# A change to a kernel

A Trainium2 kernel in raw Bass. Each change is traced through the code before it is run; then its result is given, and at the end why.

## The inputs

From the reference program:

~~~python
D_MODEL = 2048
BATCH = 1
SEQ = 256
DEPTH = 1
POOL_WINDOWS = (2, 4, 8, 16)
POOL_GROUPS = 4
POOL_GROUP_DIM = D_MODEL // 16
POOL_WIDTH = POOL_GROUPS * POOL_GROUP_DIM
GDN_HEAD_DIM = 128
GDN_HEADS = (3 * D_MODEL // 8) // GDN_HEAD_DIM
GDN_WIDTH = GDN_HEADS * GDN_HEAD_DIM
GDN_CONV = 4
GDN_CHUNK = 64
LRU_BLOCK_DIM = 128
LRU_WIDTH = D_MODEL - POOL_WIDTH - GDN_WIDTH
LRU_BLOCKS = LRU_WIDTH // LRU_BLOCK_DIM
LRU_CONV = 4
LRU_C = 8.0
IN_SIZES = (POOL_WIDTH, GDN_WIDTH, GDN_WIDTH, GDN_WIDTH, GDN_WIDTH, GDN_HEADS, GDN_HEADS, LRU_WIDTH, LRU_WIDTH)
IN_COLS = POOL_WIDTH + 4 * GDN_WIDTH + 2 * GDN_HEADS + 2 * LRU_WIDTH
D_FF = 3 * D_MODEL
FFN_CONV = 3
EPS = 1e-6
DEPTH_2 = 2
CHUNK = 64
Q_BLOCK = 128
N_BRANCH = 3
BRANCH_WIDTH = D_MODEL // 2
A_NOPE = 128
A_ROPE = 64
A_V = 128
A_HEADS = BRANCH_WIDTH // A_V
A_Q_RANK = D_MODEL // 4
A_KV_RANK = D_MODEL // 8
A_ROPE_THETA = 10000.0
B_DK = 64
B_DV = 128
B_HEADS = BRANCH_WIDTH // B_DV
B_ROT = B_DK // 4
def setup_inputs(seed=0):
    out = dict(first_inputs(seed))
    for name, value in second_inputs(seed + 1).items():
        if name != "x":
            out[name + "_2"] = value
    return out
def setup_inputs(seed=0):
    import zlib
    import numpy as np
    out = dict(_drawn_inputs(seed))
    spreads = {}
    factors = {'norm1_w': 3.225,
     'pool_b': 8.0,
     'gdn_norm_w': 5.776,
     'lru_conv_b': 2.809,
     'lru_ba': 8.0,
     'lru_bx': 8.0,
     'norm2_w': 3.378,
     'g_pre_2': 4.1,
     'a_g_cq_2': 8.0,
     'a_g_ckv_2': 8.0,
     'a_g_q_2': 8.0,
     'a_g_k_2': 8.0,
     'b_g_q_2': 8.0,
     'b_g_k_2': 8.0,
     'b_g_sub_2': 8.0,
     'c_g_q_2': 8.0,
     'c_g_k_2': 8.0,
     'c_rel_bias_2': 4.687}
    for name, (base, spread) in spreads.items():
        noise = np.random.default_rng([zlib.crc32(name.encode()), seed]).standard_normal(out[name].shape)
        drawn = base * np.exp(spread * noise) if base else spread * noise
        out[name] = jnp.asarray(drawn.astype(out[name].dtype))
    for name, factor in factors.items():
        out[name] = (out[name] * factor).astype(out[name].dtype)
    return out
~~~

## The kernel

This version passes the check below. Parts that the changes do not touch are left out, as marked.

~~~python
from contextlib import ExitStack
import concourse.bass as bass
import numpy as np
from concourse import mybir
F32 = mybir.dt.float32
F32R = mybir.dt.float32r
ALU = mybir.AluOpType
ACT = mybir.ActivationFunctionType
LN_EXP = "natural_log_exp_and_others"
GELU_TANH = "gelu_apprx_tanh_and_others"
SIGMOID = "sigmoid_and_others"
P = 128
# ... lines 13 to 17 left out
UNIT = KT * P
NEG = -1e30
POOL_WINDOWS = (2, 4, 8, 16)
GH = 6
# ... lines 22 to 28 left out
AB_COLS = (KT - 1) * 2 * GH + P
NL = 2
NH = 8
B_GDN, B_POOL, B_LRU, B_WOUT, B_FFN = 0, 6, 7, 10, 14
# ... lines 33 to 36 left out
for _name, _n in (("norm1", KT), ("norm2", KT), ("final", KT), ("gdn_conv", GH * 3 * 4), ("gdn_norm", 1),
                  ("lru_conv", LB * 4), ("lru_cb", LB), ("lru_ba", LB), ("lru_bx", LB), ("lru_lam", LB),
                  ("pool_b", 4), ("pool_scale", 4), ("ffn_conv", FT * 3), ("dt_bias", 2 * GH), ("a_log", 2 * GH), ("pre0", KT)):
# ... lines 40 to 72 left out
def shared_constants():
    t = np.arange(P)
    return np.concatenate([np.eye(P, dtype=np.float32), np.ones((P, P), np.float32),
# ... lines 76 to 80 left out
def build_program(nc, t, out):
    with ExitStack() as ctx:
        S = Semaphores(nc)
# ... lines 84 to 86 left out
        def at_least(eng, name, value):
            if isinstance(value, int) and value <= 0:
                return
            eng.wait_ge(S[name], value)
# ... lines 91 to 98 left out
        ident, ones, ones64 = shared[:, 0:P], shared[:, P:2 * P], shared[:, 2 * P:3 * P]
# ... lines 100 to 103 left out
        bank = [ctx.enter_context(nc.psum_tensor(f"bank{i}", [P, 512], F32)) for i in range(2)]
# ... lines 105 to 118 left out
        def split_hi_part(act, n, b, k, cols=UNIT):
            at_least(act, f"raw_full{b}", 16 * n + 16)
            at_least(act, "unit_done", 4 * n + b - 1)
            c = parts(cols)[k]
            act.activation(w_hi[:, b % 2, c], raw[:, b, c], ACT.Copy).then_inc(S["hi_done"], 1)
        def split_lo_part(dve, n, b, k, cols=UNIT):
            c = parts(cols)[k]
            dve.wait_ge(S["hi_done"], 8 * n + 2 * b + k + 1)
            dve.tensor_tensor(w_lo[:, b % 2, c], raw[:, b, c], w_hi[:, b % 2, c].bitcast(F32),
                              ALU.subtract).then_inc(S["lo_done"], 1)
        def split_lo(dve, n, b, cols=UNIT):
            for k in range(2):
                split_lo_part(dve, n, b, k, cols)
# ... lines 132 to 192 left out
        def sum_squares(pe, j, width=SEQ):
            pe.wait_ge(S["tile_acc"], (KT - 1) * (j + 1))
            pe.matmul(m[0][:, 0:width], ones, tn[:, 0, 0:width], start=True, stop=False)
# ... lines 196 to 198 left out
            pe.matmul(m[0][:, 0:width], ones, sqx[:, 1, 0:width], start=False, stop=True).then_inc(S["sum_mm"], 1)
# ... lines 200 to 209 left out
def first_block(nc, t, ctx, S, g):
    sb, at_least, first_tiles = g["sb"], g["at_least"], g["first_tiles"]
    load_unit, split_hi, split_hi_part, split_lo, split_lo_part, unit, unit_tiles, of = (
        g[k] for k in ("load_unit", "split_hi", "split_hi_part", "split_lo", "split_lo_part", "unit", "unit_tiles", "of"))
    x, h, ident, ones, eps = (g[k] for k in ("x", "h", "ident", "ones", "eps"))
    bank, m, shared, mixed = g["bank"], g["m"], g["shared"], g["mixed"]
# ... lines 216 to 219 left out
    with ExitStack() as scope:
# ... lines 221 to 233 left out
        beta, gate_g, gcum, bexpg, egd = (buf(n, [2, GH]) for n in ("beta", "gate_g", "gcum", "bexpg", "egd"))
        na = buf("na", 2 * GH)
        ab_sb = buf("ab_sb", [2, 2 * GH])
# ... lines 237 to 240 left out
        sq = buf("sq", [2, SEQ])
        w_ab = sq[:, :, :].rearrange("p k s -> p (k s)")[:, 0:AB_COLS]
        rs = buf("rs", [2, SEQ])
        q_t, k_t, expg, qdec = (buf(n, SEQ) for n in ("q_t", "k_t", "expg", "qdec"))
        kcols = buf("kcols", [6, P])
        gb = buf("gb", [4, P])
        dec = buf("dec", SEQ)
# ... lines 248 to 251 left out
        xm = buf("xm", [5, 2, P])
# ... lines 253 to 257 left out
        state = buf("state", P)
# ... lines 259 to 272 left out
        la, lt, lh = sig[:, 2:4, :], sq, rs
# ... lines 274 to 277 left out
        pd, py = sig, pre
# ... lines 279 to 301 left out
        def _(pool):
            pool.memset(eps[:, :], EPS).then_inc(S["eps_set"], 1)
            pool.memset(vn[:, :, :], 0.0).then_inc(S["vn_zero"], 1)
            pool.memset(xm[:, :, :, :], 0.0).then_inc(S["xm_zero"], 1)
# ... lines 306 to 310 left out
            for c in range(2, 8):
                pool.wait_ge(S["norm_sq"], c + 1)
                pool.wait_ge(S["norm_add"], c)
                pool.tensor_tensor(acc, acc, sqx[:, c % 2, :], ALU.add).then_inc(S["norm_add"], 1)
            pool.wait_ge(S["norm_add"], 8)
            pool.wait_ge(S["norm_mm"], 1)
            pool.dma_start(pool_w, t["pool_w"]).then_inc(S["pool_w_in"], 16)
            pool.dma_start(pcnt, t["pool_counts"]).then_inc(S["pool_c_in"], 16)
            def silu(i, k):
                pool.wait_ge(S["silu_r"], 4 * i + k + 1)
                pool.tensor_tensor(pre[:, k, :] if k < 3 else zs[:, :], pre[:, k, :], sig[:, k, :], ALU.mult).then_inc(S["silu"], 1)
            def gate_head(j):
                pool.wait_ge(S["silu"], 4 * j + 4)
                pool.wait_ge(S["oy"], j + 1)
                pool.tensor_tensor(oy[:, :], oy[:, :], zs[:, :], ALU.mult).then_inc(S["oz"], 1)
# ... lines 326 to 334 stand in the diff
            def gate_weights(i):
                at_least(pool, "gate_mm", 2 * i)
                pool.dma_start(gw[:, :, :, :], t["gw"][i, :, :, :, :]).then_inc(S["gw_in"], 16)
            def gated_input(i):
                pool.wait_ge(S["lru_g"], i + 1)
                pool.tensor_tensor(lg[i][:, :, 1, :], lg[i][:, :, 1, :], conv_of[i][:, :, :], ALU.mult).then_inc(S["lru_b"], 1)
            gate_weights(0)
            gate_weights(1)
            gated_input(0)
            gate_weights(2)
            gated_input(1)
            gated_input(2)
            add_squares(pool, 0)
            add_squares(pool, 1, 2 * SEQ)
        @block.scalar
        def _(act):
# ... lines 351 to 364 left out
                act.activation(ab_hi[:, :], w_ab, ACT.Copy).then_inc(S["ab_hi"], 1)
                act.wait_ge(S["norm_mm"], 1)
                act.activation(rn[:, :], m[0][:, 0:SEQ], ACT.Ln, bias=eps[:, 0:1], scale=1.0 / D).then_inc(S["norm_r"], 1)
                act.wait_ge(S["norm_r"], 1)
                act.activation(rn[:, :], rn[:, :], ACT.Exp, scale=-0.5).then_inc(S["norm_r"], 1)
            def sigmoid(i, b):
                act.wait_ge(S["silu_1p"], 4 * i + b + 1)
                act.activation(sig[:, b, :], sig[:, b, :], ACT.Ln).then_inc(S["silu_ln"], 1)
                act.wait_ge(S["silu_ln"], 4 * i + b + 1)
                act.activation(sig[:, b, :], sig[:, b, :], ACT.Exp, scale=-1.0).then_inc(S["silu_r"], 1)
            def take(i, b):
                act.wait_ge(S["u_done"], 4 * i + b + 1)
                at_least(act, ("k_normed", "k_normed", "kv_tr")[b], i)
                act.activation(pre[:, b, :], sig[:, b, :], ACT.Copy,
                               scale=vec("gdn_conv", i * 12 + 4 * b + 3)).then_inc(S["tap0"], 1)
# ... lines 380 to 397 stand in the diff
                        take(i, 0)
                        split_hi(act, i, 2)
                        activate(i, 0)
                        take(i, 1)
                        split_hi(act, i, 3)
                    elif k == 2:
# ... lines 404 to 419 stand in the diff
                    split_hi(act, B_POOL, 2)
                    split_hi(act, B_POOL, 3)
                elif k == 2:
                    split_hi(act, B_POOL + 1, 0)
            def norm_factor(j):
                act.wait_ge(S["qk_ss"], j + 1)
                act.activation(rs[:, :, :], m[0][:, :].rearrange("p (k s) -> p k s", k=2), ACT.Ln,
                               bias=eps[:, 0:1]).then_inc(S["qk_ln"], 1)
                act.wait_ge(S["qk_ln"], j + 1)
                act.activation(rs[:, :, :], rs[:, :, :], ACT.Exp, scale=-0.5).then_inc(S["qk_rs"], 1)
# ... lines 430 to 439 stand in the diff
                    for p in range(2):
                        act.activation(kcols[:, 2 * k + p, :], m[1][:, (src + p) * P:(src + p + 1) * P], ACT.Copy,
                                       scale=col[:, p, bass.ds(j, 1)]).then_inc(S["kcols"], 1)
                side(1)
                act.wait_ge(S["wu"], j + 1)
                act.activation(wu[:, :, :, :], m[1][:, :].rearrange("p (a k s) -> p a k s", a=2, k=2), ACT.Copy).then_inc(S["wu_sb"], 1)
# ... lines 446 to 463 stand in the diff
                if b == 0:
                    first_factor()
                take(0, b)
                activate(0, b)
                if b == 1:
                    split_hi(act, 0, 3)
                    act.wait_ge(S["sp_abs"], 1)
                    act.activation(sp_e[:, :], sp_t[:, :], ACT.Exp).then_inc(S["sp_e"], 1)
                    act.activation(beta[:, :, :], ab_sb[:, :, GH:2 * GH],
                                   ACT.Exp, scale=-1.0).then_inc(S["beta_e"], 1)
# ... lines 474 to 486 stand in the diff
            def gate_exponentials(i):
                if i > 0:
                    act.preload_act_table_set(LN_EXP)
                if i == 1:
                    act.wait_ge(S["mix_lo"], GH + 4)
                at_least(act, "lru_h", 2 * i - 2)
                for s in range(2):
                    act.wait_ge(S["gate_mm"], 2 * i + s + 1)
                    for k in range(2):
                        act.activation(lg[i][:, s, k, :], m[s][:, k * SEQ:(k + 1) * SEQ], ACT.Exp, scale=-1.0,
                                       bias=neg_b[:, bass.ds(k * LB + 2 * i + s, 1)]).then_inc(S["lru_ge"], 1)
            def decays(i):
                act.wait_ge(S["lru_g1"], i + 1)
                act.activation(lg[i], lg[i], ACT.Ln).then_inc(S["lru_gln"], 1)
                act.wait_ge(S["lru_gln"], i + 1)
                act.activation(lg[i], lg[i], ACT.Exp, scale=-1.0).then_inc(S["lru_g"], 1)
                act.wait_ge(S["lru_scales"], 2)
                act.wait_ge(S["lru_g"], i + 1)
                at_least(act, "lru_h", 2 * i)
                for s in range(2):
                    act.activation(la[:, s, :], lg[i][:, s, 0, :], ACT.Exp,
                                   scale=decay_cols[:, 2 * i + s:2 * i + s + 1]).then_inc(S["lru_a"], 1)
# ... lines 509 to 530 left out
            def blocks(i):
# ... lines 532 to 548 left out
                decays(i)
# ... lines 550 to 612 left out
        def _(dve):
# ... lines 614 to 620 left out
            def take(i, b):
# ... lines 622 to 624 left out
                at_least(dve, "silu", 4 * i if b == 3 else 4 * i + b - 3)
                scaled(dve, pre[:, 3, :] if b == 3 else sig[:, b, :], bank[b % 2]).then_inc(S["u_done"], 1)
            def tap(i, b, d):
                if d == 1:
                    dve.wait_ge(S["tap0"], 3 * i + b + 1)
                else:
                    dve.wait_ge(S["conv"], 9 * i + 3 * b + d - 1)
                dve.scalar_tensor_tensor(pre[:, b, d:], sig[:, b, 0:SEQ - d], vec("gdn_conv", i * 12 + 4 * b + 3 - d),
                                         pre[:, b, d:], ALU.mult, ALU.add).then_inc(S["conv"], 1)
            def one_plus(i, b):
                dve.wait_ge(S["silu_e"], 4 * i + b + 1)
                dve.tensor_scalar(sig[:, b, :], sig[:, b, :], 1e18, 1.0, ALU.min, ALU.add).then_inc(S["silu_1p"], 1)
            def gate_columns(j):
                at_least(dve, "grow", j)
                for p in range(2):
                    dve.tensor_scalar(gb[:, p, :], ones, gate_g[:, p, bass.ds(j, 1)], None, ALU.mult).then_inc(S["gb"], 1)
                    dve.tensor_scalar(gb[:, 2 + p, :], ones, beta[:, p, bass.ds(j, 1)], None, ALU.mult).then_inc(S["gb"], 1)
            def head_side(i):
# ... lines 643 to 649 stand in the diff
                        take(i, 0)
                    elif k == 2:
                        tap(i, 0, 1)
                    elif k == 3:
                        tap(i, 0, 2)
                        split_lo_part(dve, i, 2, 0)
                    elif k == 4:
                        tap(i, 0, 3)
                        split_lo_part(dve, i, 2, 1)
                    elif k == 5:
                        take(i, 1)
                        one_plus(i, 0)
                    elif k == 6:
                        tap(i, 1, 1)
                    elif k == 7:
                        tap(i, 1, 2)
# ... lines 666 to 671 stand in the diff
                        gate_columns(i)
                        take(i, 2)
                    elif k == 10:
                        tap(i, 2, 1)
                    elif k == 11:
                        tap(i, 2, 2)
                        tap(i, 2, 3)
                    elif k == 12:
                        split_lo(dve, i + 1, 0)
                    elif k == 13:
# ... lines 682 to 687 stand in the diff
                dve.wait_ge(S["unit_done"], 4 * B_POOL + b + 1)
                at_least(dve, "pool_d", b)
                scaled(dve, pu[:, PADW:], bank[b % 2]).then_inc(S["pool_u"], 1)
            def window_sum(b):
                w = POOL_WINDOWS[b]
                dve.wait_ge(S["pool_u"], b + 1)
                src, at, k = pu[:, :], 1, 0
                while at < w:
                    dst = pv[:, k % 2, :]
                    ins = dve.tensor_tensor(dst[:, PADW:], src[:, PADW:], src[:, PADW - at:PADW + SEQ - at], ALU.add)
                    ins.then_inc(S["pool_s"], 1)
                    pool_steps[0] += 1
                    dve.wait_ge(S["pool_s"], pool_steps[0])
                    src, at, k = dst, 2 * at, k + 1
                dve.tensor_tensor(pd[:, b, :], src[:, PADW:], pcnt[:, b, :], ALU.mult).then_inc(S["pool_m"], 1)
                dve.wait_ge(S["pool_m"], b + 1)
                dve.tensor_tensor(pd[:, b, :], pd[:, b, :], pu[:, PADW:], ALU.subtract).then_inc(S["pool_d"], 1)
# ... lines 705 to 711 stand in the diff
                    dve.wait_ge(S["pool_c_in"], 16)
                elif k == 2:
                    take_pool(0)
                elif k in (3, 4):
                    split_lo_part(dve, B_POOL, 2, k - 3)
                elif k == 5:
# ... lines 718 to 725 stand in the diff
                    take_pool(2)
                elif k == 12:
                    split_lo(dve, B_POOL + 1, 0)
                elif k == 13:
                    window_sum(2)
                elif k == 14:
                    take_pool(3)
                    window_sum(3)
            def qk_normed(j):
                dve.wait_ge(S["qk_rs"], j + 1)
                dve.scalar_tensor_tensor(q_t[:, :], pre[:, 0, :], float(P) ** -0.5, rs[:, 0, :], ALU.mult, ALU.mult).then_inc(S["q_normed"], 1)
# ... lines 737 to 755 stand in the diff
                dve.tensor_tensor(aa[:, :, :, :].rearrange(flat), m[3][:, :], dd[:, :, :, :].rearrange(flat),
                                  ALU.mult).then_inc(S["aa"], 1)
                dve.wait_ge(S["aa"], j + 1)
                dve.tensor_tensor(tu[:, 1, :, :], aa[:, 0, :, :], next_row.unsqueeze(1).broadcast_to([P, 2, P]),
                                  ALU.mult).then_inc(S["a1"], 1)
                dve.wait_ge(S["a1"], j + 1)
                dve.tensor_tensor(tu[:, 1, :, :], ident.unsqueeze(1).broadcast_to([P, 2, P]), tu[:, 1, :, :],
                                  ALU.subtract).then_inc(S["u1"], 1)
                dve.wait_ge(S["u1"], j + 1)
                turned()
                dve.wait_ge(S["expg"], j + 1)
                dve.tensor_tensor(qdec[:, :], q_t[:, :], expg[:, :], ALU.mult).then_inc(S["qdec"], 1)
                side("split")
                side(1)
                for lev in range(5):
                    k = 5 * j + lev
                    dve.wait_ge(S["lx"], k + 1)
                    b = 2 << lev
                    dve.tensor_tensor(low_blocks(xm[:, lev, :, :].rearrange("p k s -> p (k s)"), b),
                                      m[0][:, 0:P].rearrange("p (g c) -> p g c", c=b),
                                      level[lev].rearrange("p (g c) -> p g c", c=b), ALU.mult).then_inc(S["xm"], 1)
                    side(2 + lev)
# ... lines 778 to 781 left out
                    if lev < 4:
                        dve.wait_ge(S["tu"], k + 1)
                        turned()
                side(7)
                dve.wait_ge(S["wu_sb"], j + 1)
                for n in range(4):
                    r = slice(64 * (n % 2), 64 * (n % 2) + 64)
                    if n == 0:
                        dve.tensor_copy(vn[r, 0, :], wu[r, 1, 0, :]).then_inc(S["vn"], 1)
                    else:
                        dve.wait_ge(S["ws"], 3 * j + n)
                        dve.tensor_tensor(vn[r, n % 2, :], wu[r, 1, n // 2, :], m[2][r, 0:P], ALU.subtract).then_inc(S["vn"], 1)
                    side(8 + n)
                    if n < 3:
                        dve.wait_ge(S["ds"], 3 * j + n + 1)
                        if n == 0:
                            dve.tensor_copy(state[:, :], m[5][:, 0:P]).then_inc(S["state"], 1)
# ... lines 799 to 811 stand in the diff
                                  mixed[:, bass.ds(MIX_GDN + j, 1), 0:SEQ].bitcast(F32), ALU.subtract).then_inc(S["mix_lo"], 1)
                side(14)
            step = [0]
            def chain(ins):
                step[0] += 1
                ins.then_inc(S["gate_step"], 1)
                dve.wait_ge(S["gate_step"], step[0])
            def gate_logs():
                dve.wait_ge(S["ab_tok"], 1)
                chain(dve.tensor_copy(ab_sb[:, :, :].rearrange("p k c -> p (k c)"), m[1][:, 0:24]))
                chain(dve.tensor_tensor(sp_x[:, 0:12].rearrange("p (k c) -> p k c", k=2), ab_sb[:, :, 0:GH],
                                        vec("dt_bias").rearrange("p (k c) -> p k c", k=2), ALU.add))
                chain(dve.tensor_scalar(sp_x[:, 12:18], vec("lru_lam"), -1.0, None, ALU.mult))
                chain(dve.tensor_scalar(sp_r[:, :], sp_x[:, :], -1.0, None, ALU.mult))
                dve.tensor_tensor(sp_t[:, :], sp_x[:, :], sp_r[:, :], ALU.min).then_inc(S["sp_abs"], 1)
# ... lines 827 to 843 left out
            for b in range(3):
# ... lines 845 to 853 left out
                if b == 1:
                    dve.wait_ge(S["ab_mm"], 1)
                    dve.tensor_tensor(oy[0:2 * GH, :], m[1][0:2 * GH, 0:SEQ], rn[0:2 * GH, :], ALU.mult).then_inc(S["ab_rows"], 1)
                    split_lo(dve, 0, 3)
                    gate_logs()
            split_lo_part(dve, 1, 0, 0)
# ... lines 860 to 863 left out
            dve.wait_ge(S["gate_g"], 1)
            gate_columns(0)
            split_lo_part(dve, 1, 0, 1)
            take(0, 3)
            dve.wait_ge(S["gate_sums"], 1)
            dve.tensor_copy(sums[:, :], m[1][:, 32:60]).then_inc(S["sums_sb"], 1)
            qk_normed(0)
            dve.wait_ge(S["sums_sb"], 1)
            chain(dve.tensor_copy(gcum[:, :, :].rearrange("p k c -> p (k c)"), sums[:, 0:12]))
            dve.tensor_tensor(egd[:, :, :].rearrange("p k c -> p (k c)"), sums[:, 16:28],
                              gcum[:, :, :].rearrange("p k c -> p (k c)"), ALU.subtract).then_inc(S["gd"], 1)
            dve.wait_ge(S["exp_gc"], 1)
            bex = bexpg[:, :, :].rearrange("p k c -> p (k c)")
            dve.tensor_tensor(bex, bex, bflat, ALU.mult).then_inc(S["bexpg"], 1)
            dve.wait_ge(S["masks_in"], 16)
# ... lines 879 to 884 stand in the diff
            def pooled(b):
                dve.wait_ge(S["pool_mm"], b + 1)
                dve.tensor_scalar(py[:, b, :], m[b % 2][:, 0:SEQ], vec("pool_b", b), vec("pool_scale", b), ALU.add,
                                  ALU.mult).then_inc(S["pool_y"], 1)
            def pooled_lo(b):
                dve.wait_ge(S["mix_hi"], GH + b + 1)
                dve.tensor_tensor(mixed[:, MIX_POOL + b, SEQ:2 * SEQ], py[:, b, :], mixed[:, MIX_POOL + b, 0:SEQ].bitcast(F32),
                                  ALU.subtract).then_inc(S["mix_lo"], 1)
            def take_x(i, s):
                dve.wait_ge(S["unit_done"], 4 * (B_LRU + i) + s + 1)
                at_least(dve, "lconv", 3 * (2 * i + s) - 3)
                scaled(dve, lru_in[s], bank[s]).then_inc(S["lru_u"], 1)
            def conv(i, s):
                blk = 2 * i + s
                dve.wait_ge(S["ltap0"], blk + 1)
# ... lines 900 to 923 left out
            def recur(i):
                dve.wait_ge(S["lru_bi"], i + 1)
                at_least(dve, "mix_lo", GH + 4 + i)
# ... lines 927 to 931 left out
            def recur_lo(i):
                dve.wait_ge(S["mix_hi"], GH + 4 + i + 1)
# ... lines 934 to 968 left out
            split_lo_part(dve, B_WOUT, 1, 0)
            inputs(LB // 2 - 1)
            split_lo_part(dve, B_WOUT, 1, 1)
# ... lines 972 to 1033 left out
        def _(pe):
            def tr(out_, in_):
                return pe.transpose(out_, in_, ident)
            def free(i, b):
                at_least(pe, "u_done", 4 * i + b - 1)
            def free_pool(i, b):
                if b < 2:
                    free(i, b)
                else:
                    pe.wait_ge(S["pool_u"], b - 1)
            def filler(n, free, first=0):
                at = [8 * first]
                def fill(pieces):
                    for _ in range(pieces):
                        b, k = at[0] // 8, at[0] % 8
                        if k == 0:
                            free(n, b)
# ... lines 1051 to 1061 stand in the diff
                    pe.matmul(m[2][:, p * P:(p + 1) * P], gb[:, p, :], upto, start=True, stop=True)
# ... lines 1063 to 1069 stand in the diff
                at_least(pe, "wu_sb", j)
                for p in range(2):
                    tr(m[1][:, p * P:(p + 1) * P], k_t[:, p * P:(p + 1) * P])
                for p in range(2):
                    mm = tr(m[1][:, (2 + p) * P:(3 + p) * P], pre[:, 2, p * P:(p + 1) * P])
                mm.then_inc(S["kv_tr"], 1)
                at_least(pe, "oy", j)
                for p in range(2):
                    c = slice(p * P, (p + 1) * P)
                    pe.matmul(m[3][:, c], k_t[:, c], k_t[:, c], start=True, stop=True)
                for p in range(2):
# ... lines 1081 to 1087 stand in the diff
                    pe.wait_ge(S["t_turned"], k + 1)
                    b = 2 << lev
                    for p in range(2):
                        mm = pe.matmul(m[0][:, p * GC:(p + 1) * GC].rearrange("p (g c) -> p g c", c=b), aa[:, 0, p, :],
                                       low_blocks(tu[:, 0, p, :], b), start=True, stop=True)
                    mm.then_inc(S["lx"], 1)
                    fill(1)
                    pe.wait_ge(S["xm_zero"], 1)
                    pe.wait_ge(S["xm"], k + 1)
                    for p in range(2):
# ... lines 1098 to 1104 stand in the diff
                    pe.matmul(m[1][:, p * P:(p + 1) * P], kcols[:, 2 + p, :], tu[:, 1, p, :], start=True, stop=True)
                for p in range(2):
                    mm = pe.matmul(m[1][:, SEQ + p * P:SEQ + (p + 1) * P], tu[:, 1, p, :], kcols[:, 4 + p, :], start=True, stop=True)
                mm.then_inc(S["wu"], 1)
                fill(2)
                pe.wait_ge(S["wu_sb"], j + 1)
                pe.wait_ge(S["qdec"], j + 1)
                pe.wait_ge(S["vn_zero"], 1)
                for n in range(4):
                    p, hf = n // 2, n % 2
                    c = slice(GC * n, GC * n + GC)
                    if n:
                        pe.wait_ge(S["state"], 3 * j + n)
                        pe.matmul(m[2][:, 0:P], wu[:, 0, p, :], state[:, :], start=True, stop=True).then_inc(S["ws"], 1)
                        pe.matmul(m[3][:, c], state[:, :], qdec[:, c], start=True, stop=False)
                        fill(1)
                    pe.wait_ge(S["vn"], 4 * j + n + 1)
                    if n < 3:
                        pe.matmul(m[5][:, 0:P], kcols[:, p, :], vn[:, hf, :], start=True, stop=True).then_inc(S["ds"], 1)
                    mm = pe.matmul(m[3][:, c], vn[:, hf, :], aa[:, 1, p, GC * hf:GC * hf + GC], start=n == 0, stop=True)
                    if n < 3:
# ... lines 1126 to 1134 stand in the diff
            for e in range(2):
                last = pe.matmul(m[0][:, 0:SEQ], ones, tn[:, 0, e * SEQ:(e + 1) * SEQ], start=e == 0, stop=e == 1)
            last.then_inc(S["norm_mm"], 1)
            fill = filler(0, free, 1)
            fill(8)
            pe.wait_ge(S["ab_lo"], 1)
            for k in range(KT):
                c = slice(2 * GH * k, 2 * GH * k + P)
                a_hi, a_lo = of(h)(k)
                pe.matmul(m[1][:, 0:SEQ], ab_hi[:, c], a_hi, start=k == 0, stop=False)
                pe.matmul(m[1][:, 0:SEQ], ab_hi[:, c], a_lo, start=False, stop=False)
                last = pe.matmul(m[1][:, 0:SEQ], ab_lo[:, c], a_hi, start=False, stop=k == KT - 1)
            last.then_inc(S["ab_mm"], 1)
            fill(4)
            pe.wait_ge(S["ab_rows"], 1)
            for tok in range(2):
# ... lines 1151 to 1166 stand in the diff
                pe.wait_ge(S["pool_d"], b + 1)
                at_least(pe, "pool_y", b - 1)
                pe.matmul(m[b % 2][:, 0:SEQ], pool_w[:, b, :], pd[:, b, :], start=True, stop=True).then_inc(S["pool_mm"], 1)
            def gates(i):
                pe.wait_ge(S["lconv"], 6 * i + 6)
                pe.wait_ge(S["pool_y"], 4)
                pe.wait_ge(S["gw_in"], 16 * i + 16)
                at_least(pe, "lru_ge", 4 * i)
                for s in range(2):
                    for k in range(2):
                        mm = pe.matmul(m[s][:, k * SEQ:(k + 1) * SEQ], gw[:, s, k, :], conv_of[i][:, s, :], start=True, stop=True)
                    mm.then_inc(S["gate_mm"], 1)
            def blocks(i):
                n = B_LRU + i
                for b in range(2):
                    if i == 0:
# ... lines 1183 to 1203 left out
            def first_out(b, k0, k1):
                pe.wait_ge(S["gr"], LB - 1 + b)
                pe.wait_ge(S["mix_lo"], GH + 4 + LB // 2 - (1 if k1 < KT else 0))
# ... lines 1207 to 1276 left out
def layer_constants():
    def table(dim, theta, order):
# ... lines 1279 to 1281 left out
        cos, sin = np.ones((P, SEQ), f), np.zeros((P, SEQ), f)
# ... lines 1283 to 1291 left out
def hybrid_layers(nc, t, out, ctx, S, g):
    sb, at_least, first_tiles = g["sb"], g["at_least"], g["first_tiles"]
    load_unit, split_hi, split_lo, split_lo_part, unit, unit_tiles, of = (
        g[k] for k in ("load_unit", "split_hi", "split_lo", "split_lo_part", "unit", "unit_tiles", "of"))
    x, h, ident, ones, ones64, eps, shared = (g[k] for k in ("x", "h", "ident", "ones", "ones64", "eps", "shared"))
    bank, m, sqx, tn, rn, mid = (g[k] for k in ("bank", "m", "sqx", "tn", "rn", "mixed"))
# ... lines 1298 to 1301 left out
    with ExitStack() as scope:
# ... lines 1303 to 1325 left out
        sq, rs = sqx[:, 0, :].rearrange("p (k s) -> p k s", k=2), sqx[:, 1, :].rearrange("p (k s) -> p k s", k=2)
# ... lines 1327 to 1459 left out
        def _(pool):
# ... lines 1461 to 1470 left out
            for l in range(NL):
# ... lines 1472 to 1486 left out
                def low_squares(T, part, row, at):
                    pool.wait_ge(S["h_ss"], T)
                    for k in range(2):
                        pool.wait_ge(S[f"bank{k}"], at)
                        src = pre[:, row + 3 * k, :]
                        pool.tensor_tensor(sq[:, k, :], src, src, ALU.mult).then_inc(S["sq_full"], 1)
                    pool.wait_ge(S["sq_full"], 2 * part + 2)
                    pool.wait_ge(S["h_sq"], 2 * T + 2)
                    pool.tensor_tensor(sq_lo[:, :, :], sq, sq_hi[:, :, :].bitcast(F32), ALU.subtract).then_inc(S["sq_lo"], 1)
# ... lines 1496 to 1531 left out
        def _(act):
# ... lines 1533 to 1547 left out
            def squares(T, k, src, dst):
                act.wait_ge(S["h_ss"], T)
                act.activation(dst[:, k, :], src, ACT.Square).then_inc(S["h_sq"], 1)
# ... lines 1551 to 1584 left out
            def pair_hooks(l, j, k):
                T, pair = head_no(l, BR_A, 2 * j), l * (NH // 2) + j
                if k == 0:
# ... lines 1588 to 1590 left out
                    squares(T + 1, 0, pre[:, 1, :], sq)
                    squares(T + 1, 1, pre[:, 4, :], sq)
# ... lines 1593 to 1630 left out
            def pair_body(l, i, hooks):
                n, pair = base(l) + L_A + i, l * (NH // 2) + i
                T = head_no(l, BR_A, 2 * i)
                for b in range(4):
# ... lines 1635 to 1645 left out
                    if b == 2:
# ... lines 1647 to 1649 left out
                        squares(T, 0, bank[0][:, 0:SEQ], sq)
                        act.activation(pre[:, 0:2, :], bank[0][:, :].rearrange("p (k s) -> p k s", k=2), ACT.Copy).then_inc(S["bank0"], 1)
                    else:
                        squares(T, 1, bank[1][:, 0:SEQ], sq)
# ... lines 1654 to 1663 left out
            def head_body(l, br, two, e, hooks):
                i = 2 * two + e
                n, T = base(l) + (L_B, L_C)[br - 1] + i, head_no(l, br, i)
                for b in range(4):
# ... lines 1668 to 1671 left out
                    if b == 1:
                        for k in range(2):
                            act.wait_ge(S[f"bank{k}"], 2 * (n - N_FIRST) + 1)
                            squares(T, k, pre[:, 3 * k, :], sq_hi)
# ... lines 1676 to 1767 left out
        def _(dve):
# ... lines 1769 to 1910 left out
            def pair_body(l, i, hooks):
                n, pair = base(l) + L_A + i, l * (NH // 2) + i
                for b in range(4):
# ... lines 1914 to 1916 left out
                    else:
                        split_lo_part(dve, n + 1, 0, 0)
                        hooks(b)
                        split_lo_part(dve, n + 1, 0, 1)
# ... lines 1921 to 2067 left out
        def _(pe):
# ... lines 2069 to 2072 left out
            def norm(T, part=None, at=0, l=0, B=0):
                pe.wait_ge(S["h_sq"], 2 * T + 2)
                pe.wait_ge(S["h_ln"], T)
                if part is None:
                    pe.matmul(m[0][:, :], ones, sq.rearrange("p k s -> p (k s)"), start=True, stop=True).then_inc(S["h_ss"], 1)
# ... lines 2078 to 2233 left out
            for l in range(NL):
                n0 = base(l)
                def latent_sum(part):
                    if part < 2:
                        at_least(pe, "lat_ln", 3 * l + part)
                        pe.wait_ge(S["lat_acc"], 4 * l + (3, 4)[part])
                        pe.matmul(m[0][:, part * SEQ:(part + 1) * SEQ], ones, y[:, (8, 12)[part], :], start=True,
# ... lines 2241 to 2303 left out
def first_layout(i):
# ... lines 2305 to 2321 left out
    conv = i["gdn_conv_w"][0].reshape(4, 3, GH, P).transpose(3, 2, 1, 0).reshape(P, -1)
    lconv = i["lru_conv_w"][0].reshape(4, LB, P).transpose(2, 1, 0).reshape(P, -1)
    fconv = i["ffn_conv_w"][0].reshape(3, FT, P).transpose(2, 1, 0).reshape(P, -1)
    def tokens(v):
        return np.broadcast_to(cat([v, v])[None], (P, 2 * GH))
# ... lines 2327 to 2333 left out
    return {"x": i["x"][0].T.reshape(KT, P, SEQ).transpose(1, 0, 2), "w1": w1, "v1": v1,
            "w_ab": np.pad(cat([a, bt], 1).reshape(KT, P, 2 * GH).transpose(1, 0, 2).reshape(P, -1),
                           ((0, 0), (0, AB_COLS - KT * 2 * GH))), "gw": gw,
# ... lines 2337 to 2395 left out
~~~

## The check

Each version is built for the chip and then run in the instruction-level simulator with its race detector on. The run must end, and the outputs must be finite and agree with the reference within bounds. A version can fail by a data race, a semaphore race, a deadlock, NaN or inf, wrong values, a read of memory that it has not written, or a refusal by the build. The simulator fills memory that was never written with NaN and refuses most reads of bytes that still belong to an earlier tile.

## Change 1, to the kernel above

~~~diff
--- before.py
+++ after.py
@@ -326,9 +326,10 @@
             for k in range(4):
                 silu(0, k)
             with pool.Fori(1, GH) as i:
-                for k in range(3):
-                    silu(i, k)
+                silu(i, 0)
+                silu(i, 1)
                 gate_head(i - 1)
+                silu(i, 2)
                 pool.wait_ge(S["oz"], i)
                 silu(i, 3)
             gate_head(GH - 1)
@@ -380,18 +381,18 @@
             def take_z(i):
                 act.wait_ge(S["u_done"], 4 * i + 4)
                 act.activation(sig[:, 3, :], pre[:, 3, :], ACT.Exp, scale=-1.0).then_inc(S["silu_e"], 1)
-            def activate(i, b):
+            def inverse_sigmoid(i, b):
                 act.wait_ge(S["conv"], 9 * i + 3 * b + 3)
                 act.activation(sig[:, b, :], pre[:, b, :], ACT.Exp, scale=-1.0).then_inc(S["silu_e"], 1)
+            def activate(i, b):
+                inverse_sigmoid(i, b)
                 sigmoid(i, b)
             def squares(i):
                 act.wait_ge(S["silu"], 4 * i + 2)
                 act.activation(sq[:, :, :], pre[:, 0:2, :], ACT.Square).then_inc(S["qk_sq"], 1)
             def head_side(i):
                 def side(k):
-                    if k == "split":
-                        split_hi_part(act, i, 1, 0)
-                    elif k == 0:
+                    if k == 0:
                         split_hi_part(act, i, 1, 1)
                         sigmoid(i - 1, 3)
                     elif k == 1:
@@ -404,16 +405,17 @@
                         activate(i, 1)
                         take(i, 2)
                         split_hi(act, i + 1, 0)
+                        squares(i)
                     elif k == 3:
-                        squares(i)
-                        activate(i, 2)
-                    else:
+                        inverse_sigmoid(i, 2)
+                    elif k == 4:
+                        sigmoid(i, 2)
+                        split_hi_part(act, i + 1, 1, 0)
+                    elif k == 5:
                         take_z(i)
                 return side
             def pool_side(k):
-                if k == "split":
-                    split_hi_part(act, B_POOL, 1, 0)
-                elif k == 0:
+                if k == 0:
                     split_hi_part(act, B_POOL, 1, 1)
                     sigmoid(GH - 1, 3)
                 elif k == 1:
@@ -430,10 +432,10 @@
             def decay_rows(j):
                 act.wait_ge(S["grow"], j + 1)
                 act.activation(expg[:, :], m[2][:, 0:SEQ], ACT.Exp).then_inc(S["expg"], 1)
-            def mix(j, side, more=True):
-                side("split")
+            def decay_exponentials(j):
                 act.wait_ge(S["dec"], 2 * j + 2)
                 act.activation(dec[:, :], dec[:, :], ACT.Exp).then_inc(S["edec"], 1)
+            def mix(j, side, more=True):
                 side(0)
                 act.wait_ge(S["kv_tr"], j + 1)
                 for k, (src, col) in enumerate(((0, egd), (0, bexpg), (2, beta))):
@@ -446,18 +448,20 @@
                 side(2)
                 act.wait_ge(S["o_done"], j + 1)
                 act.activation(osq[:, :], m[3][:, 0:SEQ], ACT.Square).then_inc(S["osq"], 1)
+                if more:
+                    decay_rows(j + 1)
                 act.wait_ge(S["oss"], j + 1)
                 act.activation(ors[:, :], m[4][:, 0:SEQ], ACT.Ln, bias=eps[:, 0:1], scale=1.0 / P).then_inc(S["oln"], 1)
                 act.wait_ge(S["oln"], j + 1)
                 act.activation(ors[:, :], ors[:, :], ACT.Exp, scale=-0.5).then_inc(S["ors"], 1)
                 side(3)
                 if more:
+                    decay_exponentials(j + 1)
                     norm_factor(j + 1)
                 act.wait_ge(S["oz"], j + 1)
                 act.activation(mixed[:, bass.ds(MIX_GDN + j, 1), 0:SEQ], oy[:, :].unsqueeze(1), ACT.Copy).then_inc(S["mix_hi"], 1)
-                if more:
-                    decay_rows(j + 1)
                 side(4)
+                side(5)
             for b in range(3):
                 if b < 2:
                     split_hi(act, 0, b + 1)
@@ -474,13 +478,15 @@
                     act.activation(na[:, :], vec("a_log"), ACT.Exp).then_inc(S["a_exp"], 1)
                     squares(0)
                     split_hi(act, 1, 0)
+            decay_rows(0)
             norm_factor(0)
-            decay_rows(0)
             take_z(0)
             act.wait_ge(S["sums_sb"], 1)
             act.activation(bexpg[:, :, :], sums[:, 0:12].rearrange("p (k c) -> p k c", k=2), ACT.Exp).then_inc(S["exp_gc"], 1)
             act.wait_ge(S["gd"], 1)
             act.activation(egd[:, :, :], egd[:, :, :], ACT.Exp).then_inc(S["egd"], 1)
+            decay_exponentials(0)
+            split_hi_part(act, 1, 1, 0)
             with act.Fori(1, GH) as i:
                 mix(i - 1, head_side(i))
             mix(GH - 1, pool_side, False)
@@ -643,7 +649,6 @@
                 def side(k):
                     if k == 0:
                         one_plus(i - 1, 3)
-                        split_lo_part(dve, i, 1, 0)
                     elif k == "split":
                         split_lo_part(dve, i, 1, 1)
                     elif k == 1:
@@ -666,6 +671,7 @@
                         split_lo_part(dve, i, 3, 0)
                     elif k == 8:
                         tap(i, 1, 3)
+                    elif k == "state":
                         split_lo_part(dve, i, 3, 1)
                     elif k == 9:
                         one_plus(i, 1)
@@ -682,6 +688,7 @@
                         one_plus(i, 2)
                     elif k == 14:
                         take(i, 3)
+                        split_lo_part(dve, i + 1, 1, 0)
                 return side
             pool_steps = [0]
             def take_pool(b):
@@ -705,7 +712,6 @@
             def pool_side(k):
                 if k == 0:
                     one_plus(GH - 1, 3)
-                    split_lo_part(dve, B_POOL, 1, 0)
                 elif k == "split":
                     split_lo_part(dve, B_POOL, 1, 1)
                     dve.wait_ge(S["pads"], 2)
@@ -718,8 +724,10 @@
                     window_sum(0)
                 elif k == 6:
                     take_pool(1)
-                elif k in (7, 8):
-                    split_lo_part(dve, B_POOL, 3, k - 7)
+                elif k == 7:
+                    split_lo_part(dve, B_POOL, 3, 0)
+                elif k == "state":
+                    split_lo_part(dve, B_POOL, 3, 1)
                 elif k == 9:
                     window_sum(1)
                 elif k == 11:
@@ -737,19 +745,21 @@
                 dve.tensor_tensor(k_t[:, :], pre[:, 1, :], rs[:, 1, :], ALU.mult).then_inc(S["k_normed"], 1)
             def turned():
                 dve.transpose(tu_flat[:, 0:SEQ], tu_flat[:, SEQ:2 * SEQ]).then_inc(S["t_turned"], 1)
-            def mix(j, side, more=True):
+            def decays(j):
                 dve.wait_ge(S["grow"], j + 1)
                 dve.wait_ge(S["expg"], j + 1)
                 for p in range(2):
                     dve.tensor_scalar(dec[:, p * P:(p + 1) * P], m[2][:, p * P:(p + 1) * P],
                                       gcum[:, p, bass.ds(j, 1)], 0.0, ALU.subtract, ALU.min).then_inc(S["dec"], 1)
-                side(0)
+            def decay_blocks(j):
                 dve.wait_ge(S["edec"], j + 1)
                 dec2 = dec[:, :].rearrange("p (k s) -> p k s", k=2)
                 dve.tensor_tensor(dd[:, 1, :, :], dec2, upto.unsqueeze(1).broadcast_to([P, 2, P]), ALU.mult).then_inc(S["decm"], 1)
                 dve.wait_ge(S["decm"], j + 1)
                 dve.tensor_tensor(dd[:, 0, :, :], dd[:, 1, :, :], m[2][:, SEQ:2 * SEQ].rearrange("p (k s) -> p k s", k=2),
                                   ALU.mult).then_inc(S["decb"], 1)
+            def mix(j, side, more=True):
+                side(0)
                 dve.wait_ge(S["decb"], j + 1)
                 dve.wait_ge(S["kkq"], j + 1)
                 flat = "p a k s -> p (a k s)"
@@ -799,13 +809,18 @@
                         else:
                             dve.scalar_tensor_tensor(state[:, :], state[:, :], expg[:, GC * n + GC - 1:GC * n + GC],
                                                      m[5][:, 0:P], ALU.mult, ALU.add).then_inc(S["state"], 1)
+                    if n == 0:
+                        side("state")
                 side(12)
+                if more:
+                    decays(j + 1)
                 dve.wait_ge(S["ors"], j + 1)
                 at_least(dve, "mix_hi", j)
                 dve.scalar_tensor_tensor(oy[:, :], m[3][:, 0:SEQ], vec("gdn_norm"), ors[:, :], ALU.mult,
                                          ALU.mult).then_inc(S["oy"], 1)
                 side(13)
                 if more:
+                    decay_blocks(j + 1)
                     qk_normed(j + 1)
                 dve.wait_ge(S["mix_hi"], j + 1)
                 dve.tensor_tensor(mixed[:, bass.ds(MIX_GDN + j, 1), SEQ:2 * SEQ], oy[:, :].unsqueeze(1),
@@ -879,6 +894,9 @@
             dve.wait_ge(S["xm_zero"], 1)
             dve.wait_ge(S["bexpg"], 1)
             dve.wait_ge(S["egd"], 1)
+            decays(0)
+            decay_blocks(0)
+            split_lo_part(dve, 1, 1, 0)
             with dve.Fori(1, GH) as i:
                 mix(i - 1, head_side(i))
             mix(GH - 1, pool_side, False)
@@ -1051,11 +1069,7 @@
                         unit_tiles(pe, n, b, of(h), bank[b % 2][:, 0:SEQ], 2 * k, 2 * k + 2)
                         at[0] += 1
                 return fill
-            def mix(j, fill):
-                pe.wait_ge(S["qk_sq"], j + 1)
-                at_least(pe, "xm", 5 * j)
-                pe.matmul(m[0][:, :], ones, sq[:, :, :].rearrange("p k s -> p (k s)"), start=True, stop=True).then_inc(S["qk_ss"], 1)
-                fill(2)
+            def decay_sums(j):
                 pe.wait_ge(S["gb"], 4 * j + 4)
                 at_least(pe, "vn", 4 * j)
                 for p in range(2):
@@ -1063,7 +1077,11 @@
                 for p in range(2):
                     mm = pe.matmul(m[2][:, SEQ + p * P:SEQ + (p + 1) * P], gb[:, 2 + p, :], ident, start=True, stop=True)
                 mm.then_inc(S["grow"], 1)
-                fill(2)
+            def mix(j, fill, more=True):
+                pe.wait_ge(S["qk_sq"], j + 1)
+                at_least(pe, "xm", 5 * j)
+                pe.matmul(m[0][:, :], ones, sq[:, :, :].rearrange("p k s -> p (k s)"), start=True, stop=True).then_inc(S["qk_ss"], 1)
+                fill(4)
                 pe.wait_ge(S["k_normed"], j + 1)
                 pe.wait_ge(S["silu"], 4 * j + 3)
                 pe.wait_ge(S["sums_sb"], 1)
@@ -1081,7 +1099,7 @@
                     c = slice(p * P, (p + 1) * P)
                     mm = pe.matmul(m[3][:, SEQ + p * P:SEQ + (p + 1) * P], k_t[:, c], q_t[:, c], start=True, stop=True)
                 mm.then_inc(S["kkq"], 1)
-                fill(5)
+                fill(4)
                 at_least(pe, "oln", j)
                 for lev in range(5):
                     k = 5 * j + lev
@@ -1098,7 +1116,7 @@
                         mm = pe.matmul(m[4][:, p * GC:(p + 1) * GC].rearrange("p (g c) -> p g c", c=b), xm[:, lev, p, :],
                                        high_blocks(tu[:, 1, p, :], b), start=True, stop=True)
                     mm.then_inc(S["ltu"], 1)
-                    fill(2 if lev < 2 else 1)
+                    fill(2 if lev < 4 else 1)
                 pe.wait_ge(S["tu"], 5 * j + 5)
                 pe.wait_ge(S["kcols"], 6 * j + 6)
                 for p in range(2):
@@ -1126,9 +1144,11 @@
                         fill(1)
                 mm.then_inc(S["o_done"], 1)
                 fill(1)
+                if more:
+                    decay_sums(j + 1)
                 pe.wait_ge(S["osq"], j + 1)
                 pe.matmul(m[4][:, 0:SEQ], ones, osq[:, :], start=True, stop=True).then_inc(S["oss"], 1)
-                fill(2)
+                fill(1)
             unit(pe, 0, 0, of(h), [(bank[0][:, 0:SEQ], 0, KT, True, True)], normed(pe, 0))
             pe.wait_ge(S["const_in"], 16)
             pe.wait_ge(S["norm_add"], 8)
@@ -1151,16 +1171,18 @@
                 last = pe.matmul(m[1][:, 12 * tok:12 * tok + 12], oy[0:2 * GH, tok * P:(tok + 1) * P],
                                  ident[0:2 * GH, 0:2 * GH], start=True, stop=True)
             last.then_inc(S["ab_tok"], 1)
-            fill(12)
+            fill(11)
             pe.wait_ge(S["masks_in"], 16)
             pe.wait_ge(S["gate_g"], 1)
             flat = gate_g[:, :, :].rearrange("p k c -> p (k c)")
             pe.matmul(m[1][:, 32:44], upto, flat, start=True, stop=True)
             pe.matmul(m[1][:, 44:48], upto, flat[:, 0:4], start=True, stop=True)
             pe.matmul(m[1][:, 48:60], g["ones64"], flat, start=True, stop=True).then_inc(S["gate_sums"], 1)
+            fill(1)
+            decay_sums(0)
             with pe.Fori(1, GH) as i:
                 mix(i - 1, filler(i, free))
-            mix(GH - 1, filler(B_POOL, free_pool))
+            mix(GH - 1, filler(B_POOL, free_pool), False)
             def pooled(b):
                 pe.wait_ge(S["pool_w_in"], 16)
                 pe.wait_ge(S["oss"], GH)
~~~

### Trace

1. Hunks in order.
- Pool loop: `gate_head(i - 1)` moves ahead of `silu(i, 2)`.
- ACT: `activate` is split into `inverse_sigmoid` and `sigmoid`. `squares(i)` moves to side 2, `inverse_sigmoid(i, 2)` is at side 3, `sigmoid(i, 2)` and `split_hi_part(i + 1, 1, 0)` are at side 4, `take_z` is at side 5.
- ACT mix: `decay_rows(j + 1)` goes after `osq`, `decay_exponentials(j + 1)` after side 3. The prologue gains both for head 0 and `split_hi_part(act, 1, 1, 0)`.
- DVE: low part (i,1,0) moves to the previous side 14 and (i,3,1) to side "state". `decays` and `decay_blocks` run one head ahead (`dec`, `dd`, `m[2]`).
- PE: `decay_sums` runs one head ahead (`m[2]`, `gb`, `grow`), and the fill counts change.

2. Pool. Could `gate_head(i-1)` block something needed for its own `oy`? `silu(i,0)` and `silu(i,1)` still come first. `oy` for head i-1 needs `ors`, hence `oss` and `osq`, none of which needs `silu(i,2)`. `silu(i,2)` needs `silu_r` 4i+3, from ACT side 4, after `mix_hi`, which needs `oz`. With the old order, Pool would sit in `silu(i,2)` waiting for side 4 while ACT waited for `oz`. The move is what keeps that from becoming a cycle.

3. `squares(i)` at side 2 waits `silu` 4i+2. The two sigmoids precede it on ACT (sides 1 and 2), and Pool reaches both multiplies without `gate_head`. Its overwrite of `sq` against the `qk_ss` matmul of head i-1: ACT already passed `qk_ss` in `norm_factor(i-1)`. This is ordered.

4. Fill totals. PE mix now has 4 + 4, levels 5 + (2+2+2+2+1), 2 after `wu`, 6 in the n loop, 1, 1: 8+14+2+6+2 = 32 pieces, that is 4 tiles of 8. The prologue from tile 1: 8+4+11+1 = 24. Both totals agree with the old ones.

5. Piece positions: 0–3 before `kkq`, 4–7 after it; level 0 takes 8–10, level 1 11–13, level 2 14–16, level 3 17–19, level 4 20–21; 22–23 after `wu`; 24 at n=0, 25–26, 27–28, 29; 30 after `o_done`, 31 after `oss`. Can a piece wait on a split that itself waits on later PE work?
- Piece 8 needs low part (i,1,0): done at the previous side 14.
- Piece 11 needs (i,1,1): DVE "split", before level 0.
- Piece 16 (level 2) needs (i,2,0): DVE side 3, level 1. Its high half is in ACT side 1 and needs `unit_done` 4i+1, piece 7. `free(i,2)` needs `take(i,0)`, also after piece 7.
- Piece 19 needs (i,2,1): side 4, level 2.
- Piece 24 needs (i,3,0): side 7, before `vn`. Its high half needs `unit_done` 4i+2, piece 15, and ACT's `take(i,1)`, fed by DVE side 5.
- Piece 27 (n=2) needs (i,3,1): side "state" at n=0.
No piece waits on itself. The pool unit: piece 16 needs `pool_u` 1 (side 2), piece 24 needs `pool_u` 2 (side 6, after piece 15 and `window_sum(0)`). That also closes. The exact `lo_done` wait lies in lines left out.

6. Early split (i+1,1,0). It overwrites `w_hi` slot 1, last used by tile (i,3). The wait `at_least(act, "unit_done", 4 * n + b - 1)` gives 4(i+1)+0 = 4i+4, after piece 31. The prologue value is 4, after the added `fill(1)`. `split_lo_part` waits `hi_done` 8(i+1)+3. ACT order is (i+1,0) at side 2, (i+1,1,0) at side 4, (i+1,1,1) at next side 0, so the counts match. For i=5 the unit is 6 = `B_POOL`, which `pool_side` continues with part 1. DVE order agrees: 12, 14, then "split".

7. `m[2]`. `decay_sums(j+1)` writes all 512 columns; does DVE still read `m[2][r, 0:P]` for `vn`? `at_least(pe, "vn", 4 * j)` with j+1 is 4j+4, all four of head j. For j=0 it is 4, for j=4 it is 20. ACT's `decay_rows` reads after `grow`; DVE `decays` waits `expg`, so two engines do not read the bank together, which the Trainium skill's PSUM page forbids per bank and quadrant. The next PE write there, `ws`, waits `state` 3(j+1)+1, which DVE issues after waiting on `decb` j+2. Every reader is finished by then.

8. `expg` is overwritten earlier. Head j's readers are `qdec` and the state updates at n=1,2. PE waits `state` 3j+3 and `qdec` j+1 before reaching `decay_sums(j+1)`, and ACT waits `grow` j+2. The chain covers both readers by completion increments.

9. `dec` and `dd`. `decays(j+1)` writes `dec` after DVE waited `decm` j+1, so the old read is complete. `decay_blocks(j+1)` writes `dd` after the product into `aa`, on which DVE waited (`aa` j+1). `dec` to ACT goes by `dec` 2(j+1)+2 and back by `edec` j+2. The allocation of `dd` is left out.

10. `gb`. `gate_columns(i)` at side 9 waits `grow` i, already met since `decay_sums(i-1)` was issued one head earlier. `decay_sums(i)` waits `gb` 4i+4. The last head passes `more=False` on PE, ACT and DVE, and `pool_side` makes no columns: six `grow`, twelve `dec`, six `edec`, consistent.

11. End-of-head cycle check, j=0, i=1. PE: `o_done`, piece 30, `decay_sums(1)`. ACT: `osq`, `decay_rows(1)`. DVE: side 12, `decays(1)`, then `ors`. PE `oss` needs only `osq`. ACT side 3 needs `conv` 18 (side 11). ACT `decay_exponentials(1)` needs `dec` 4, before DVE's `ors` wait. `norm_factor(1)` needs `qk_ss` 2, whose `qk_sq` came at side 2. DVE: `oy`, side 13's `one_plus` fed by side 3, `decay_blocks`, `qk_normed`. ACT: `oz`, `mix_hi`, side 4, then `take_z` on `u_done` 8 from DVE side 14. DVE's low split there needs ACT side 4, which precedes `take_z`. No cycle.

12. Prologue. `decay_rows(0)` now precedes `norm_factor(0)`. PE issues `decay_sums(0)` before `qk_ss`, needing `gb` 4, which DVE writes before it waits on `qk_rs`. DVE's `take(0,3)` needs piece 31, after `gate_sums`, needing only `gate_g` and masks; DVE passed `gate_g` earlier. `decays(0)` follows `egd`; ACT then waits `dec` 2. `gcum` was completed by `chain`. This drains.

13. Late `silu(5,2)` against `pd = sig`: `window_sum(2)` writes `sig[:, 2]` at side 13 of head 5. PE waited `silu` 4·5+3 = 23 before head 5's transposes, so the Pool read is long done.

14. Weighing. The riskiest new access is the write of `m[2]` for head j+1 during head j's tail, with the rewrite of `expg` behind it. PE's wait for `vn` 4j+4, made in the n loop at n=3 and repeated by `at_least(pe, "vn", 4 * j)`, now called with j+1, closes both. No fault is left standing; the remaining risk is the hidden aliasing of `dd` and hidden waits. The forecast is that this version passes.

Verdict before the run: it passes the check (chance of passing: 88 in 100).

### Result

The version passed the check. It also gave the right result on a Trainium2 chip.

## Why change 1 passed

A near version failed with a data race:

~~~text
PsumBankConflict: PSUM bank conflict (core 0): DVE READ(m2) and the earlier Activation READ(m2) both use PSUM bank 4, partitions 0-31, and nothing orders them: the earlier instruction is Activation instruction #89 and engine DVE is only synchronized with Activation instructions through #86.
Prior Instruction I-506 : ACT Activation wait:S[grow]>=R[Activation_tmp_487] out=[dt.float32@expg_set:[[256, 128], [1, 256]]] in=[dt.float32@m2_set:[[512, 128], [1, 256]], 0, 1, 0] func=ActivationFunctionType.Exp  update:S[expg]++1
[cut]
~~~

From that version to this one:

~~~diff
--- before.py
+++ after.py
@@ -748,4 +748,5 @@
             def decays(j):
                 dve.wait_ge(S["grow"], j + 1)
+                dve.wait_ge(S["expg"], j + 1)
                 for p in range(2):
                     dve.tensor_scalar(dec[:, p * P:(p + 1) * P], m[2][:, p * P:(p + 1) * P],
~~~

`grow` only says that PE has written `m[2]`. It then releases two readers at once: ACT's `decay_rows`, which reads `m[2][:, 0:SEQ]` into `expg`, and DVE's `decays`, which subtracts from the same columns. The change moves `decays` into the preceding head's tail and `decay_rows` earlier within it, where the pair still needs its own order. `dve.wait_ge(S["expg"], j + 1)` supplies it: the increment sits on the ACT instruction, so DVE reads only after ACT's read completes.

The near version lacks exactly that line and fails with DVE READ(m2) against Activation READ(m2), bank 4, partitions 0-31. The ACT side, I-506, waits on `grow` and updates `expg`; the DVE side is likely the `tensor_scalar` of `decays`. In the kernel before the change the same `expg` wait stood at the head of DVE's `mix`.

The deciding rule is in the Trainium skill's PSUM page and agrees with the message: two engines may not access one bank and quadrant together, reads against reads included. The page reports a hardware error and wrong data on such collisions; no chip run of the near version is shown.

The early PE rewrite of `m[2]` is held by PE's wait for `vn` 4j+4 in the n loop, which `at_least(pe, "vn", 4 * j)`, called with j + 1, repeats, together with the DVE waits.

The trace in hindsight. Step 7 decided it: it named the `expg` wait as what keeps ACT and DVE from reading the bank together, the pair that the near version's run exposes. Step 1 is false: "The prologue gains both for head 0". Only `decay_exponentials(0)` is new there; `decay_rows(0)` already stood after `norm_factor(0)` and is moved ahead of it, as step 12 has it. The recounted totals, 32 and 24 pieces, hold. Step 14 ranks the `m[2]` rewrite above the paired read, though step 7 covers both. Steps 5 and 9 left the `lo_done` wait and the allocation of `dd` unseen; the pass shows no fault from them in the simulator.

To carry over. When work on a PSUM bank is moved ahead in a loop, check that readers on different engines that share a bank and quadrant are ordered among themselves, for example by completion waits, since one producer's semaphore releases them together and read against read collides too.
